# Second buffer for the turned expert activations, with the tensor engine's down-projection and last combine reordered

A Trainium2 kernel in raw Bass, reviewed for correctness before it was run.

## The reference

~~~python
import jax, jax.numpy as jnp
from jax import lax
import numpy as np
D_MODEL = 1024
BATCH = 1
SEQ = 256
DEPTH = 1
MEM_LEN = 256
MOBA_HEAD_DIM = 64
MOBA_HEADS = (D_MODEL // 2) // MOBA_HEAD_DIM
MOBA_WIDTH = MOBA_HEADS * MOBA_HEAD_DIM
MOBA_BLOCK = 256
MOBA_TOPK = 3
MOBA_Q_CHUNK = 16
GDN_HEAD_DIM = 128
GDN_HEADS = (D_MODEL // 2) // GDN_HEAD_DIM
GDN_WIDTH = GDN_HEADS * GDN_HEAD_DIM
GDN_CONV = 4
GDN_CHUNK = 64
MIX_WIDTH = MOBA_WIDTH + GDN_WIDTH
IN_SPLITS = [MOBA_WIDTH, MOBA_WIDTH, MOBA_WIDTH, 3 * GDN_WIDTH, GDN_WIDTH, GDN_HEADS, GDN_HEADS]
IN_PROJ_WIDTH = sum(IN_SPLITS)
XATTN_HEADS = 4
XATTN_HEAD_DIM = 128
XATTN_WIDTH = XATTN_HEADS * XATTN_HEAD_DIM
N_EXPERTS = 32
TOP_K = 4
D_FF_EXPERT = D_MODEL
SWIGLU_LIMIT = 7.0
SWIGLU_ALPHA = 1.702
MOE_BLOCK = 128
RMS_EPS = 1e-6
kernel_name = 'hybrid_moba_gdn_moe_block'
def rms_norm(x, g):
    xf = x.astype(jnp.float32)
    y = xf * lax.rsqrt(jnp.mean(xf * xf, axis=-1, keepdims=True) + RMS_EPS)
    return (y * g.astype(jnp.float32)).astype(x.dtype)
def l2norm(x):
    xf = x.astype(jnp.float32)
    return (xf * lax.rsqrt(jnp.sum(xf * xf, axis=-1, keepdims=True) + RMS_EPS)).astype(x.dtype)
def split_last(t, sizes):
    return jnp.split(t, np.cumsum(sizes)[:-1].tolist(), axis=-1)
def moba_attention(q, k, v):
    B, S, H, d = q.shape
    s_pad = -(-S // MOBA_BLOCK) * MOBA_BLOCK
    pad = ((0, 0), (0, s_pad - S), (0, 0), (0, 0))
    q, k, v = (jnp.pad(t, pad).transpose(0, 2, 1, 3) for t in (q, k, v))
    nb = s_pad // MOBA_BLOCK
    k_sel_n = min(MOBA_TOPK, nb)
    k_blk = k.reshape(B, H, nb, MOBA_BLOCK, d)
    v_blk = v.reshape(B, H, nb, MOBA_BLOCK, d)
    k_mean = jnp.mean(k_blk.astype(jnp.float32), axis=3)
    gate = jnp.einsum('bhsd,bhnd->bhsn', q.astype(jnp.float32), k_mean)
    q_blk = jnp.arange(s_pad) // MOBA_BLOCK
    past = jnp.arange(nb)[None, :] < q_blk[:, None]
    gate = jnp.where(past[None, None], gate, -jnp.inf)
    _, sel_idx = lax.top_k(gate, k_sel_n)
    sel_valid = jnp.arange(k_sel_n)[None, :] < q_blk[:, None]
    scale = d ** -0.5
    b_ix = jnp.arange(B)[:, None, None, None]
    h_ix = jnp.arange(H)[None, :, None, None]
    def chunk_attend(c):
        start = c * MOBA_Q_CHUNK
        q_c = lax.dynamic_slice_in_dim(q, start, MOBA_Q_CHUNK, axis=2)
        sel_c = lax.dynamic_slice_in_dim(sel_idx, start, MOBA_Q_CHUNK, axis=2)
        valid_c = lax.dynamic_slice_in_dim(sel_valid, start, MOBA_Q_CHUNK, axis=0)
        blk = start // MOBA_BLOCK
        k_own = lax.dynamic_index_in_dim(k_blk, blk, axis=2, keepdims=False)
        v_own = lax.dynamic_index_in_dim(v_blk, blk, axis=2, keepdims=False)
        k_g = k_blk[b_ix, h_ix, sel_c]
        v_g = v_blk[b_ix, h_ix, sel_c]
        s_sel = jnp.einsum('bhqd,bhqkjd->bhqkj', q_c, k_g).astype(jnp.float32) * scale
        s_sel = jnp.where(valid_c[None, None, :, :, None], s_sel, -jnp.inf)
        s_sel = s_sel.reshape(B, H, MOBA_Q_CHUNK, k_sel_n * MOBA_BLOCK)
        q_pos = start + jnp.arange(MOBA_Q_CHUNK)
        k_pos = blk * MOBA_BLOCK + jnp.arange(MOBA_BLOCK)
        s_own = jnp.einsum('bhqd,bhjd->bhqj', q_c, k_own).astype(jnp.float32) * scale
        s_own = jnp.where((k_pos[None, :] <= q_pos[:, None])[None, None], s_own, -jnp.inf)
        p = jax.nn.softmax(jnp.concatenate([s_sel, s_own], axis=-1), axis=-1).astype(v.dtype)
        p_sel = p[..., :k_sel_n * MOBA_BLOCK].reshape(B, H, MOBA_Q_CHUNK, k_sel_n, MOBA_BLOCK)
        p_own = p[..., k_sel_n * MOBA_BLOCK:]
        return (jnp.einsum('bhqkj,bhqkjd->bhqd', p_sel, v_g)
                + jnp.einsum('bhqj,bhjd->bhqd', p_own, v_own))
    out = lax.map(chunk_attend, jnp.arange(s_pad // MOBA_Q_CHUNK))
    out = out.transpose(1, 0, 3, 2, 4).reshape(B, s_pad, H, d)
    return out[:, :S]
def causal_short_conv(x, w):
    S = x.shape[1]
    xp = jnp.pad(x, ((0, 0), (GDN_CONV - 1, 0), (0, 0)))
    return sum(w[j] * xp[:, j:j + S] for j in range(GDN_CONV))
def gated_delta_rule(q, k, v, g, beta):
    B, S, H, dk = q.shape
    dv = v.shape[-1]
    out_dtype = v.dtype
    C = GDN_CHUNK
    N = S // C
    f32 = jnp.float32
    def to_chunks(t):
        t = jnp.moveaxis(t.astype(f32), 2, 1)
        return t.reshape(B, H, N, C, *t.shape[3:])
    q, k, v, g, beta = (to_chunks(t) for t in (q, k, v, g, beta))
    q = q * dk ** -0.5
    g = jnp.cumsum(g, axis=-1)
    idx = jnp.arange(C)
    causal = idx[:, None] >= idx[None, :]
    strict = idx[:, None] > idx[None, :]
    decay = jnp.exp(jnp.where(causal, g[..., :, None] - g[..., None, :], -jnp.inf))
    k_beta = k * beta[..., None]
    a_strict = jnp.where(strict, jnp.einsum('bhnid,bhnjd->bhnij', k_beta, k) * decay, 0.0)
    rhs = jnp.concatenate([v * beta[..., None], k_beta * jnp.exp(g)[..., None]], axis=-1)
    uw = lax.linalg.triangular_solve(a_strict + jnp.eye(C, dtype=f32), rhs,
                                     left_side=True, lower=True, unit_diagonal=True)
    u, w = uw[..., :dv], uw[..., dv:]
    qk = jnp.einsum('bhnid,bhnjd->bhnij', q, k) * decay
    g_last = g[..., -1]
    q_dec = q * jnp.exp(g)[..., None]
    k_dec = k * jnp.exp(g_last[..., None] - g)[..., None]
    xs = tuple(jnp.moveaxis(t, 2, 0) for t in (u, w, qk, q_dec, k_dec, g_last))
    def step(state, inp):
        u_n, w_n, qk_n, qd_n, kd_n, gl_n = inp
        v_new = u_n - jnp.einsum('bhck,bhkv->bhcv', w_n, state)
        o_n = (jnp.einsum('bhck,bhkv->bhcv', qd_n, state)
               + jnp.einsum('bhij,bhjv->bhiv', qk_n, v_new))
        state = state * jnp.exp(gl_n)[..., None, None] + jnp.einsum('bhck,bhcv->bhkv', kd_n, v_new)
        return state, o_n
    _, o = lax.scan(step, jnp.zeros((B, H, dk, dv), f32), xs)
    o = o.transpose(1, 0, 3, 2, 4).reshape(B, S, H, dv)
    return o.astype(out_dtype)
def gated_deltanet(qkv, z, b, a, conv_w, A_log, dt_bias, norm_g):
    B, S, _ = qkv.shape
    qkv = jax.nn.silu(causal_short_conv(qkv, conv_w))
    q, k, v = (t.reshape(B, S, GDN_HEADS, GDN_HEAD_DIM) for t in jnp.split(qkv, 3, axis=-1))
    q, k = l2norm(q), l2norm(k)
    beta = jax.nn.sigmoid(b.astype(jnp.float32))
    g = -jnp.exp(A_log.astype(jnp.float32)) * jax.nn.softplus(a.astype(jnp.float32) + dt_bias.astype(jnp.float32))
    o = gated_delta_rule(q, k, v, g, beta)
    o = rms_norm(o, norm_g) * jax.nn.silu(z).reshape(B, S, GDN_HEADS, GDN_HEAD_DIM)
    return o.reshape(B, S, GDN_WIDTH)
def parallel_mixer(h, w_in, conv_w, A_log, dt_bias, gdn_norm_g, moba_norm_g, w_out):
    B, S, _ = h.shape
    proj = h @ w_in
    mq, mk, mv, gqkv, gz, gb, ga = split_last(proj, IN_SPLITS)
    heads = lambda t: t.reshape(B, S, MOBA_HEADS, MOBA_HEAD_DIM)
    o_moba = moba_attention(heads(mq), heads(mk), heads(mv)).reshape(B, S, MOBA_WIDTH)
    o_moba = rms_norm(o_moba, moba_norm_g)
    o_gdn = gated_deltanet(gqkv, gz, gb, ga, conv_w, A_log, dt_bias, gdn_norm_g)
    return jnp.concatenate([o_moba, o_gdn], axis=-1) @ w_out
def memory_cross_attention(h, m, w_q, w_kv, w_o):
    B, S, _ = h.shape
    M = m.shape[1]
    q = (h @ w_q).reshape(B, S, XATTN_HEADS, XATTN_HEAD_DIM)
    k, v = (t.reshape(B, M, XATTN_HEADS, XATTN_HEAD_DIM) for t in jnp.split(m @ w_kv, 2, axis=-1))
    s = jnp.einsum('bshd,bmhd->bhsm', q, k).astype(jnp.float32) * XATTN_HEAD_DIM ** -0.5
    p = jax.nn.softmax(s, axis=-1).astype(v.dtype)
    o = jnp.einsum('bhsm,bmhd->bshd', p, v).reshape(B, S, XATTN_WIDTH)
    return o @ w_o
def moe_ffn(h, router_w, router_b, w_gate_up, b_gate_up, w_down, b_down):
    B, S, D = h.shape
    T = B * S
    hf = h.reshape(T, D)
    logits = (hf @ router_w + router_b).astype(jnp.float32)
    top_logits, top_idx = lax.top_k(logits, TOP_K)
    gates = jax.nn.softmax(top_logits, axis=-1).astype(h.dtype)
    n_rows = T * TOP_K
    flat_e = top_idx.reshape(-1)
    flat_tok = jnp.arange(n_rows, dtype=jnp.int32) // TOP_K
    flat_gate = gates.reshape(-1)
    order = jnp.argsort(flat_e)
    e_sorted = flat_e[order]
    counts = jnp.bincount(flat_e, length=N_EXPERTS)
    padded = (counts + MOE_BLOCK - 1) // MOE_BLOCK * MOE_BLOCK
    group_start = jnp.cumsum(counts) - counts
    padded_end = jnp.cumsum(padded)
    padded_start = padded_end - padded
    dest = padded_start[e_sorted] + (jnp.arange(n_rows) - group_start[e_sorted])
    n_blocks = -(-n_rows // MOE_BLOCK) + N_EXPERTS
    R = n_blocks * MOE_BLOCK
    row_tok = jnp.zeros((R,), jnp.int32).at[dest].set(flat_tok[order])
    row_gate = jnp.zeros((R,), h.dtype).at[dest].set(flat_gate[order])
    block_expert = jnp.minimum(
        jnp.searchsorted(padded_end, jnp.arange(n_blocks) * MOE_BLOCK, side='right'), N_EXPERTS - 1)
    x_rows = hf[row_tok].reshape(n_blocks, MOE_BLOCK, D)
    def expert_block(args):
        xb, e = args
        gu = xb @ w_gate_up[e] + b_gate_up[e]
        gate, up = gu[..., :D_FF_EXPERT], gu[..., D_FF_EXPERT:]
        gate = jnp.minimum(gate, SWIGLU_LIMIT)
        up = jnp.clip(up, -SWIGLU_LIMIT, SWIGLU_LIMIT)
        act = (up + 1.0) * gate * jax.nn.sigmoid(SWIGLU_ALPHA * gate)
        return act @ w_down[e] + b_down[e]
    y_rows = lax.map(expert_block, (x_rows, block_expert))
    y = jnp.zeros_like(hf).at[row_tok].add(y_rows.reshape(R, D) * row_gate[:, None])
    return y.reshape(B, S, D)
def setup_inputs(seed: int = 0) -> dict:
    key = jax.random.key(seed)
    ks = jax.random.split(key, 32)
    f32 = jnp.float32
    nrm = lambda k, shape, s: jax.random.normal(k, shape, f32) * s
    gain = lambda k, n: 1.0 + 0.01 * jax.random.normal(k, (DEPTH, n), f32)
    L = DEPTH
    dt = jnp.exp(jax.random.uniform(ks[6], (L, GDN_HEADS), f32, np.log(1e-3), np.log(1e-1)))
    return {
        'x': nrm(ks[0], (BATCH, SEQ, D_MODEL), 1.0),
        'mem': nrm(ks[1], (BATCH, MEM_LEN, D_MODEL), 1.0),
        'norm_mix_g': gain(ks[2], D_MODEL),
        'w_in': nrm(ks[3], (L, D_MODEL, IN_PROJ_WIDTH), D_MODEL ** -0.5),
        'gdn_conv_w': nrm(ks[4], (L, GDN_CONV, 3 * GDN_WIDTH), GDN_CONV ** -0.5),
        'gdn_A_log': jnp.log(jax.random.uniform(ks[5], (L, GDN_HEADS), f32, 1.0, 16.0)),
        'gdn_dt_bias': dt + jnp.log(-jnp.expm1(-dt)),
        'gdn_norm_g': gain(ks[7], GDN_HEAD_DIM),
        'moba_norm_g': gain(ks[8], MOBA_WIDTH),
        'w_out': nrm(ks[9], (L, MIX_WIDTH, D_MODEL), MIX_WIDTH ** -0.5),
        'norm_xattn_g': gain(ks[10], D_MODEL),
        'norm_mem_g': gain(ks[11], D_MODEL),
        'xattn_w_q': nrm(ks[12], (L, D_MODEL, XATTN_WIDTH), D_MODEL ** -0.5),
        'xattn_w_kv': nrm(ks[13], (L, D_MODEL, 2 * XATTN_WIDTH), D_MODEL ** -0.5),
        'xattn_w_o': nrm(ks[14], (L, XATTN_WIDTH, D_MODEL), XATTN_WIDTH ** -0.5),
        'norm_ffn_g': gain(ks[15], D_MODEL),
        'router_w': nrm(ks[16], (L, D_MODEL, N_EXPERTS), D_MODEL ** -0.5),
        'router_b': nrm(ks[17], (L, N_EXPERTS), 0.01),
        'w_gate_up': nrm(ks[18], (L, N_EXPERTS, D_MODEL, 2 * D_FF_EXPERT), D_MODEL ** -0.5),
        'b_gate_up': nrm(ks[19], (L, N_EXPERTS, 2 * D_FF_EXPERT), 0.01),
        'w_down': nrm(ks[20], (L, N_EXPERTS, D_FF_EXPERT, D_MODEL), D_FF_EXPERT ** -0.5),
        'b_down': nrm(ks[21], (L, N_EXPERTS, D_MODEL), 0.01),
        'final_norm_g': 1.0 + 0.01 * jax.random.normal(ks[22], (D_MODEL,), f32),
    }
def reference(x, mem, norm_mix_g, w_in, gdn_conv_w, gdn_A_log, gdn_dt_bias, gdn_norm_g,
              moba_norm_g, w_out, norm_xattn_g, norm_mem_g, xattn_w_q, xattn_w_kv, xattn_w_o,
              norm_ffn_g, router_w, router_b, w_gate_up, b_gate_up, w_down, b_down, final_norm_g):
    for l in range(DEPTH):
        x = x + parallel_mixer(rms_norm(x, norm_mix_g[l]), w_in[l], gdn_conv_w[l], gdn_A_log[l],
                               gdn_dt_bias[l], gdn_norm_g[l], moba_norm_g[l], w_out[l])
        x = x + memory_cross_attention(rms_norm(x, norm_xattn_g[l]), rms_norm(mem, norm_mem_g[l]),
                                       xattn_w_q[l], xattn_w_kv[l], xattn_w_o[l])
        x = x + moe_ffn(rms_norm(x, norm_ffn_g[l]), router_w[l], router_b[l], w_gate_up[l],
                        b_gate_up[l], w_down[l], b_down[l])
    return rms_norm(x, final_norm_g)
_drawn_inputs = setup_inputs
def setup_inputs(seed=0):
    import zlib
    import numpy as np
    out = dict(_drawn_inputs(seed))
    spreads = {}
    factors = {'gdn_norm_g': 5.091,
     'moba_norm_g': 2.737,
     'norm_xattn_g': 8.0,
     'norm_mem_g': 8.0,
     'b_gate_up': 64.0,
     'b_down': 64.0,
     'final_norm_g': 180.434,
     'norm_ffn_g': 8.0,
     'router_b': 27.005}
    for name, (base, spread) in spreads.items():
        noise = np.random.default_rng([zlib.crc32(name.encode()), seed]).standard_normal(out[name].shape)
        drawn = base * np.exp(spread * noise) if base else spread * noise
        out[name] = __import__('jax').numpy.asarray(drawn.astype(out[name].dtype))
    for name, factor in factors.items():
        out[name] = (out[name] * factor).astype(out[name].dtype)
    return out
~~~

## The kernel before

This version passed the check below.

Parts that the change does not touch are left out, as marked.

~~~python
from contextlib import ExitStack
import numpy as np
import concourse.bass as bass
from concourse import mybir
F32 = mybir.dt.float32
BF16 = mybir.dt.bfloat16
I32 = mybir.dt.int32
U32 = mybir.dt.uint32
ALU = mybir.AluOpType
ACT = mybir.ActivationFunctionType
AX = mybir.AxisListType
P = 128
HALF = 64
D_MODEL = 1024
SEQ = 256
TILES = SEQ // P
KB = D_MODEL // P
GH = 4
MH = 8
MHD = 64
LEVELS = 6
E = 32
TOPK = 4
SLOTS = 64
PASSES = SEQ // SLOTS
PAIRS = E // 2
RING = 6
SLOT = 4096
PAIR_CHUNKS = 12
LONE_PLACES = [6, 7, 8]
TWIN_PLACES = [(1, 2), (3, 4), (5, 0)]
LONE_CHUNKS = {0: 0, 3: 1, 4: 2, 7: 3}
TWIN_CHUNKS = {1: 0, 5: 1, 8: 2, 10: 3}
TURN_PAIRS = 3
TURN_USES = 4
BY_HALVES = 4
TURNS = 3
FIRST_LOADS = [(0, 1), (0, 2), (0, 5), (0, 6), (0, 0), (0, 8), (0, 3), (0, 4), (0, 9), (0, 7), (0, 10), (0, 11),
               (1, 0), (1, 3), (1, 1), (1, 2)]
EPS = 1e-6
NEG = -1.0e30
LIMIT = 7.0
GATHER_BANK, GATED_BANK, GATE_BANK, UP_BANK, ACT_T_BANK, Y_BANK = (0, 5), 6, (1, 3), (2, 4), (0, 5), 6
COMBINE_BANK = {1: 1, 0: 3}
ALPHA = 1.702
W_ORDER = ["gdn_k", "gdn_q", "gdn_v", "mem_k", "moba_v", "moba_q", "moba_k", "gdn_z", "mem_v",
           "out_a", "out_b", "x_q", "x_o"]
PRE = len(W_ORDER)
ROWS = {"mix": 0, "mem": 8, "xattn": 16, "ffn": 24, "moba": 32, "gdn": 36, "conv": 37}
N_ROWS = 37 + 4 * 12
EARLY = [("const_cols", 3), ("x_T0", 0), ("x_T1", 1), ("gdn_k", 2), ("gdn_ba", 3), ("gdn_q", 0), ("mem_T0", 1),
         ("tok_k", 3), ("mem_T1", 2), ("gdn_v", 3), ("tok_q", 1), ("cum_g", 2), ("row_g", 0), ("mem_k", 2),
         ("k_T", 1), ("q_T", 0), ("kk", 1), ("qk", 0), ("tok_v", 3)]
MIDDLE = ["moba_v.0", "swap1", "moba_v.1", "solve_T1", "moba_v.2", "swap2", "moba_v.3", "solve_T2",
# ... lines 55 to 60 left out
LATE = ["mix_out0", "mix_out1", "x_hT0", "x_q0", "x_hT1", "x_q1", "x_score0", "x_score1", "x_probs_T0", "x_pv0",
        "x_out0", "x_probs_T1", "x_pv1", "x_out1", "f_T0", "logits0", "f_T1", "logits1", "slots", "count"]
def lay_out_jobs():
    jobs, chain = list(EARLY), 1
    for name in MIDDLE:
        base, _, quarter = name.partition(".")
        if quarter:
            if quarter == "0":
                jobs.append((base, 3))
        elif base.startswith(("score", "probs_T", "pv")):
            jobs.append((base, 2))
        else:
            jobs.append((base, chain % 2))
            chain += 1
    jobs += [(name, (n + 2) % 4) for n, name in enumerate(LATE)]
# ... lines 76 to 80 left out
JOBS = lay_out_jobs()
def bass_hybrid_block(nc, x, mem, norm_mix_g, w_in, gdn_conv_w, gdn_A_log, gdn_dt_bias, gdn_norm_g,
                      moba_norm_g, w_out, norm_xattn_g, norm_mem_g, xattn_w_q, xattn_w_kv, xattn_w_o,
                      norm_ffn_g, router_w, router_b, w_gate_up, b_gate_up, w_down, b_down, final_norm_g, out):
    with ExitStack() as ctx:
        sems = {}
        def S(name):
            if name not in sems:
                sems[name] = ctx.enter_context(nc.semaphore(name))
            return sems[name]
        ring = ctx.enter_context(nc.sbuf_tensor("ring", [P, RING * SLOT], F32))
        work = ctx.enter_context(nc.sbuf_tensor("work", [P, 27136], F32))
        small = ctx.enter_context(nc.sbuf_tensor("small", [P, 1440], F32))
        def area(at, *dims):
# ... lines 95 to 100 left out
            return v
        X, HT, M1, M2, M3, TOK, ZZ = 0, 2048, 4096, 8192, 10240, 13312, 16384
        QKT, MQ, MK, MV, OM, KM, VM, PP, PT = 17408, 18432, 20480, 21504, 22528, 23552, 24576, 25600, 26368
        x_sb = area(X, TILES, D_MODEL)
        hT = area(HT, KB, SEQ)
        oT = area(HT, KB, SEQ)
        mem_sb = area(M1, TILES, D_MODEL)
        memT = area(M1 + 2048, KB, SEQ)
        a_mat = area(M1, 8, P)
        ba_parts = area(KM, SEQ)
        w_ba = area(PT, KB, 32)
        level_l = area(M1 + 1024, 8, P)
        inv = area(M3, 8, P)
        inv_T = area(TOK, 8, P)
        decay_T = area(MK, 8, P)
        decay = area(OM, 8, P)
        u_sb = area(M1, 8, P)
        w_T = area(M1 + 1024, 8, P)
        square = area(M2, 16, P)
        g_rep = area(M2, 8, P)
        kbg = area(M2, 8, P)
        k_dec = area(M2 + 1024, 8, P)
        xn = area(M3, TILES, D_MODEL)
        conv = area(M3, 12, SEQ)
        k_T = area(M3, 8, P)
        q_T = area(M3 + 1024, 8, P)
        swap = area(M3 + 2048, 8, P)
        state = area(M3 + 2048, 4, P)
        o_tmp = area(M3 + 2560, 4, P)
        tok = area(TOK, 24, P)
        tok_k, tok_q, tok_v = tok[:, 0:8, :], tok[:, 8:16, :], tok[:, 16:24, :]
        o_gdn = tok_q
        rows = area(ZZ, P)
        z_sb = area(ZZ, 8, P)
        qk_T = area(QKT, 8, P)
        mq_T = area(MQ, 4, SEQ)
        mk_T = area(MK, 4, SEQ)
        mv_sb = area(MV, TILES, 512)
        o_moba = area(OM, TILES, 512)
        km_T = area(KM, 4, SEQ)
        vm_sb = area(VM, TILES, 512)
        m_p = area(PP, 2, 384)
        m_pT = area(PT, 2, 384)
        xq_T = area(MK, 4, SEQ)
        x_p = [area(M2, 4, SEQ), area(M2 + 1024, 4, SEQ)]
        x_pT = area(M1, 8, SEQ)
        bias_raw = area(TOK, 3072)
        bias_hi = work[:, MV:MV + 1536].bitcast(BF16)
        bias_mid = work[:, PP:PP + 1536].bitcast(BF16)
        split = [work[:, MQ + 1024 * s:MQ + 1024 * s + 1024].bitcast(BF16).rearrange("p (a b) -> p a b", b=D_MODEL)
                 for s in range(3)]
        remainder = area(M2, TILES, D_MODEL)
        xg_T = [area(M3 + 512 * s, KB, SLOTS) for s in range(2)]
        act_T = area(M3 + 1024, 4, P)
        gate_sb = area(M3 + 1536, 512)
        up_sb = area(M3 + 2048, 512)
        sig_sb = area(M3 + 2560, 512)
        y_sb = area(HT, 2, 512)
        g_T = area(HT + 1024, 2, SEQ)
        pick_gated = area(HT + 1536, TILES, 3 * SLOTS)
        pick = [work[:, HT + 1920 + 64 * s:HT + 1984 + 64 * s].bitcast(BF16).rearrange("p (a b) -> p a b", b=SLOTS)
                for s in range(2)]
        extra = {6: area(TOK, SLOT), 7: area(M1, SLOT), 8: area(MV + 1536, SLOT)}
        final_gain = area(M2, D_MODEL)
        square_junk = area(M2 + D_MODEL, 2, 512)
        half_of = lambda t, h: x_sb[:, t, 512 * h:512 * h + 512]
        at = [0]
        def tiny(n, dt=F32):
            w = n if dt == F32 or dt == I32 or dt == U32 else (n + 1) // 2
            v = small[:, at[0]:at[0] + w]
            at[0] += w
            return v if dt == F32 else v.bitcast(dt)
        ident = tiny(P)
        cols = tiny(N_ROWS)
        tri = tiny(P)
        causal = tiny(384, BF16).rearrange("p (a b) -> p a b", b=P)
        level_mask = tiny(LEVELS * P, BF16).rearrange("p (a b) -> p a b", b=P)
        fold = tiny(32)
        iota_s = tiny(SLOTS)
        ffn_gain = tiny(KB)
        before = tiny(P, BF16)
        ones = tiny(P, BF16)
        ss, rstd = tiny(TILES), tiny(TILES)
        mem_ss, mem_rstd = tiny(TILES), tiny(TILES)
# ... lines 185 to 218 left out
        def idx_tiles():
            b = M2
            return (work[:, b:b + 128].bitcast(I32), work[:, b + 128:b + 129].bitcast(I32),
                    work[:, b + 256:b + 384].bitcast(I32), work[:, b + 384:b + 390].bitcast(I32),
                    work[:, b + 400:b + 406].bitcast(I32), area(b + 512, P), area(b + 640, 6), area(b + 650, 6))
        ps = ctx.enter_context(nc.psum_tensor("ps", [P, 4096], F32))
        def bank(b):
            return ps[:, 512 * b:512 * b + 512]
        def pair(name):
# ... lines 228 to 265 left out
        def place(s):
            return slot(s) if s < RING else extra[s]
        def uses_before_experts(s):
            return len(range(s, PRE, RING)) if s < RING else 0
        def chunk_place(i, c):
            if c in LONE_CHUNKS:
                n = len(LONE_CHUNKS) * i + LONE_CHUNKS[c]
                return LONE_PLACES[n % 3], n // 3, False
            second = c not in TWIN_CHUNKS
            n = len(TWIN_CHUNKS) * i + TWIN_CHUNKS[c - second]
# ... lines 276 to 301 left out
        def _(sp):
# ... lines 303 to 313 left out
            for name, src in (("mix", row(norm_mix_g)), ("mem", row(norm_mem_g)), ("xattn", row(norm_xattn_g)),
                              ("ffn", row(norm_ffn_g)), ("moba", row(moba_norm_g)), ("gdn", gdn_norm_g),
                              ("conv", gdn_conv_w[0].rearrange("j (c p) -> (j c) p", p=P))):
                r = ROWS[name]
                sp.dma_start(rows[r:r + src.shape[0], :], src).then_inc(S("rows_loaded"), 16)
            for n, name in enumerate(W_ORDER):
                s = n % RING
# ... lines 321 to 389 left out
            for b in range(4):
                landed = S(f"slot_loaded{s}" if b == 3 else f"piece_loaded{b}")
                sp.dma_start(place(s)[:, D_MODEL * b:D_MODEL * (b + 1)],
                             half_rows(last, 11)[:, D_MODEL * b:D_MODEL * (b + 1)]).then_inc(landed, 16)
            sp.wait_ge(S("count_ready"), 1)
            most = sp.value_load(count_i[0:1, 0:1], min_val=0, max_val=SEQ)
# ... lines 396 to 410 left out
        def _(pool):
# ... lines 412 to 415 left out
            nc.gpsimd.iota(p_row, pattern=[[1, P]], base=0, channel_multiplier=0)
            nc.gpsimd.iota(p_col, pattern=[[0, 1]], base=0, channel_multiplier=1).then_inc(S("indices_ready"), 1)
            nc.gpsimd.memset(w_ba, 0.0).then_inc(S("w_ba_zeroed"), 1)
            own(pool, nc.gpsimd.memset(tri, 1.0), "pool_step")
            own(pool, nc.gpsimd.affine_select(out=tri, in_=tri, compare_op=ALU.is_ge, fill=0.0, base=0,
                                              pattern=[[1, P]], channel_multiplier=-1), "pool_step")
            nc.gpsimd.memset(tri[0:HALF, HALF:P], 0.0).then_inc(S("tri_ready"), 1)
            own(pool, nc.gpsimd.memset(causal, 0.0), "pool_step")
            for b in (0, 2):
# ... lines 425 to 427 left out
            nc.gpsimd.iota(iota_s, pattern=[[1, SLOTS]], base=0, channel_multiplier=0,
                           allow_small_or_imprecise_dtypes=True).then_inc(S("iota_ready"), 1)
            own(pool, nc.gpsimd.memset(before, 1.0), "pool_step")
            nc.gpsimd.affine_select(out=before, in_=before, compare_op=ALU.is_gt, fill=0.0, base=0,
# ... lines 432 to 434 left out
            nc.gpsimd.iota(iota_e, pattern=[[1, E]], base=0, channel_multiplier=0,
                           allow_small_or_imprecise_dtypes=True).then_inc(S("iota_e_ready"), 1)
            pool.wait_ge(S("iota_e_ready"), 1)
            for s in range(3):
                nc.gpsimd.iota(part_no[32 * s:32 * s + 32], pattern=[[0, 1]], base=0, channel_multiplier=1,
                               allow_small_or_imprecise_dtypes=True).then_inc(S("part_no_ready"), 1)
                pool.wait_ge(S("part_no_ready"), s + 1)
        @block.scalar
        def _(act):
# ... lines 444 to 471 left out
            act.wait_ge(S("ba_parts"), 1)
            nc.scalar.copy(ba_parts, pair("gdn_ba")[:, 0:SEQ]).then_inc(S("ba_parts_moved"), 1)
            silu_conv(0, "gdn_k")
            filled(act, "gdn_ba")
# ... lines 476 to 508 left out
            for name in MIDDLE:
                base = name.partition(".")[0]
                if name.startswith("score"):
                    moba_probs(int(name[-1]))
                elif name.startswith("probs_T"):
                    filled(act, name)
                    drain_done(nc.scalar.copy(m_pT, halves(name)[:, :, 0:384]), name)
                elif name.startswith("swap"):
                    evacuate(name, swap, blocks(name))
                elif name == "moba_v.3":
                    evacuate(base, mv_sb, halves(base))
                elif name == "moba_q.3":
                    evacuate(base, mq_T, pair(base).rearrange("p (b n) -> p b n", n=SEQ))
                elif name == "moba_k.3":
                    evacuate(base, mk_T, pair(base).rearrange("p (b n) -> p b n", n=SEQ))
                elif name == "gdn_z.3":
                    filled(act, base)
                    drain_done(nc.scalar.activation(z_sb, blocks(base), ACT.Silu), base)
                elif name == "u":
                    evacuate("u", u_sb, blocks("u"))
# ... lines 529 to 550 left out
            act.wait_ge(S("bias_loaded"), 96)
            nc.scalar.copy(bias_hi[0:96, :], bias_raw[0:96, :]).then_inc(S("bias_high"), 1)
            for t in range(TILES):
                drained(act, f"mix_out{t}")
                squares(x_sb, xn[:, t, :], ss, t, "x1_squared")
                root(by_tile(rstd, t), "x1_mean", t + 1, "x1_root")
                if t == 0:
                    act.wait_ge(S("bias_rest"), 1)
                    nc.scalar.copy(bias_mid[0:96, :], bias_raw[0:96, :]).then_inc(S("bias_mid"), 1)
                    act.wait_ge(S("bias_mid"), 1)
                    nc.scalar.copy(bias_hi[32:64, :], bias_mid[32:64, :]).then_inc(S("bias_placed"), 1)
                    act.wait_ge(S("bias_rest"), 2)
                    nc.scalar.copy(bias_hi[64:96, :], bias_raw[64:96, :]).then_inc(S("biases_ready"), 1)
            load_table(ACT.Exp)
            for t in range(TILES):
# ... lines 566 to 569 left out
                sc = pair(f"x_score{t}").rearrange("p (b n) -> p b n", n=SEQ)
                for h in range(GH):
                    last = nc.scalar.activation(x_p[t][:, h, :], sc[:, h, :], ACT.Exp,
                                                bias=x_bias[:, 4 * t + h:4 * t + h + 1], scale=P ** -0.5,
                                                accum_out=x_sum[:, 4 * t + h:4 * t + h + 1])
                drain_done(last, f"x_score{t}")
            load_table(ACT.Sqrt)
            for t in range(TILES):
                evacuate(f"x_pv{t}", oT[:, 0:4, t * P:(t + 1) * P], blocks(f"x_pv{t}")[:, 0:4, :])
            def split_high(t):
                act.wait_ge(S("x2_normed"), t + 1)
                nc.scalar.copy(split[0][:, t, :], xn[:, t, :]).then_inc(S("split_high"), 1)
            def split_mid(t):
                act.wait_ge(S("split_rest"), t + 1)
                nc.scalar.copy(split[1][:, t, :], remainder[:, t, :]).then_inc(S("split_mid"), 1)
            def top_exp(t):
                act.wait_ge(S("top_bias_ready"), t + 1)
                nc.scalar.activation(top_e[:, t, 0:TOPK], top8[:, t, 0:TOPK], ACT.Exp, bias=top_bias[:, t:t + 1],
                                     accum_out=top_s[:, t:t + 1]).then_inc(S("top_exp"), 1)
            for t in range(TILES):
                drained(act, f"x_out{t}")
                squares(x_sb, xn[:, t, :], ss, t, "x2_squared")
                root(by_tile(rstd, t), "x2_mean", t + 1, "x2_root")
                if t == 0:
                    split_high(0)
            split_mid(0)
            split_high(1)
            top_exp(0)
            split_mid(1)
            top_exp(1)
            def expert(n, b):
                act.wait_ge(S("gate_clipped"), n)
                nc.scalar.activation(sig_sb, gate_sb, ACT.Sigmoid, scale=ALPHA).then_inc(S("gate_sigmoid"), 1)
                act.wait_ge(S("act_T_filled"), n + 1)
                nc.scalar.copy(act_T, bank(b).rearrange("p (b n) -> p b n", n=P)).then_inc(S("act_T_ready"), 1)
            def move_y(rows, after, name):
                act.wait_ge(S("down_filled"), after)
                nc.scalar.copy(y_sb[rows, 0, :], bank(Y_BANK)[rows]).then_inc(S(name), 1)
            def expert_pairs(base):
                with act.Fori(0, PAIRS - 1) as i:
                    expert(act.snap(base + 2 * i + 1), ACT_T_BANK[0])
                    m = act.snap(base + 2 * i + 2)
                    expert(m, ACT_T_BANK[1])
                    move_y(slice(0, P), m, "y0_ready")
                n, m = act.snap(base + E - 1), act.snap(base + E)
                expert(n, ACT_T_BANK[0])
                expert(m, ACT_T_BANK[1])
                move_y(slice(0, HALF), n, "y_early")
                move_y(slice(HALF, P), m, "y0_ready")
            act.wait_ge(S("split_low"), TILES)
            act.dma_start(final_gain, final_norm_g.partition_broadcast(P)).then_inc(S("final_gain_loaded"), 16)
            act.sem_inc(S("y0_ready"), 1)
            act.wait_ge(S("count_ready"), 1)
            most = act.value_load(count_i[0:1, 0:1], min_val=0, max_val=SEQ)
            expert_pairs(0)
            with act.If(most > SLOTS):
                with act.Fori(1, PASSES) as r:
                    with act.If(most > r * SLOTS):
                        expert_pairs(r * E)
            load_table(ACT.Sqrt)
            def half_squares(t, h, n):
                act.wait_ge(S("x3_half"), n)
                if n > 2:
                    act.wait_ge(S("x3_squared"), n - 2)
                nc.scalar.activation(square_junk[:, h, :], half_of(t, h), ACT.Square,
                                     accum_out=half_ss[:, 2 * t + h:2 * t + h + 1]).then_inc(S("x3_squared"), 1)
            def tile_root(t, n, squared):
                act.wait_ge(S("x3_bias"), n)
                act.wait_ge(S("x3_squared"), squared)
                nc.scalar.activation(by_tile(rstd, t), half_ss[:, 2 * t + 1:2 * t + 2], ACT.Sqrt,
                                     scale=1.0 / D_MODEL, bias=half_bias[:, t:t + 1]).then_inc(S("x3_root"), 1)
            half_squares(1, 0, 1)
            half_squares(1, 1, 2)
            half_squares(0, 0, 3)
            tile_root(1, 1, 2)
            half_squares(0, 1, 4)
            tile_root(0, 2, 4)
        @block.vector
        def _(v):
# ... lines 649 to 656 left out
            def tile_mean(t, tag):
                mean(ss[:, t:t + 1], rstd[:, t:t + 1], D_MODEL, f"{tag}_squared", t + 1, f"{tag}_mean")
            def tile_normed(t, tag):
                invert(rstd[:, t:t + 1], f"{tag}_root", t + 1)
# ... lines 661 to 678 left out
            gained_T("x_T1", hT, 1, "mix")
            mean(mem_ss, mem_rstd, D_MODEL, "mem_squared", TILES, "mem_mean")
            invert(mem_rstd, "mem_root")
            normalise(mem_sb, mem_sb, mem_rstd, "memn_ready")
# ... lines 683 to 697 left out
            def convolve(n, name):
                filled(v, name)
                src = pair(name).rearrange("p (b n) -> p b n", n=SEQ)
                for j in (3, 2, 1, 0):
                    back = 3 - j
                    for b in range(4):
# ... lines 704 to 707 left out
                        if j == 3:
                            ins = nc.vector.tensor_scalar(dst, src[:, b, :], w, None, ALU.mult)
                        else:
                            ins = nc.vector.scalar_tensor_tensor(dst, src[:, b, 0:SEQ - back], w, dst,
                                                                 ALU.mult, ALU.add)
                        if b == 3 and j > 0:
                            step(ins)
                        elif b == 3:
# ... lines 716 to 1035 left out
            def swiglu(k, n):
# ... lines 1037 to 1048 left out
                nc.vector.tensor_tensor(up_sb, up_sb, sig_sb, ALU.mult).then_inc(S("act_ready"), 1)
            def add_combined(before):
                for k, t in enumerate((1, 0)):
                    v.wait_ge(S("combine_filled"), 2 * before + k + 1)
                    b = COMBINE_BANK[t]
                    nc.vector.tensor_tensor(x_sb[:, t, :], x_sb[:, t, :], ps[:, 512 * b:512 * b + 1024],
                                            ALU.add).then_inc(S("combined"), 1)
                    v.wait_ge(S("combined"), 2 * before + k + 2)
            def pair_of_experts(r, i, before, n, m, last, open_ended=False):
                v.wait_ge(S("gated_T_filled"), before + 1)
                nc.vector.tensor_copy(g_T, bank(GATED_BANK).rearrange("p (a b) -> p a b", b=SEQ)) \
                    .then_inc(S("gated_T_ready"), 1)
# ... lines 1061 to 1065 left out
                if last:
                    v.wait_ge(S("down_filled"), n)
                    nc.vector.tensor_copy(y_sb[HALF:P, 1, :], bank(Y_BANK + 1)[HALF:P]).then_inc(S("y_early"), 1)
                rows_left = slice(0, HALF) if last else slice(0, P)
                v.wait_ge(S("down_filled"), m)
                nc.vector.tensor_copy(y_sb[rows_left, 1, :], bank(Y_BANK + 1)[rows_left]).then_inc(S("y_ready"), 1)
                if not open_ended:
                    add_combined(before)
# ... lines 1074 to 1078 left out
            def move_slots(r):
                v.wait_ge(S("expert_stepped"), PAIRS * r + PAIRS)
                nc.vector.tensor_scalar(slot_m, slot_m, float(SLOTS), None, ALU.subtract) \
                    .then_inc(S("slots_moved"), 1)
            def expert_pass(r, before_gates, first_one=False):
                first = E * r
                nc.vector.memset(expert_no[0:96], 0.0).then_inc(S("expert_reset"), 1)
# ... lines 1086 to 1136 left out
        def _(pe):
# ... lines 1138 to 1386 left out
            def x_out(t, between):
# ... lines 1388 to 1391 left out
                for n in range(2 * GH):
                    half, h = n // GH, n % GH
                    if n in between:
                        between[n](1)
                    last = nc.tensor.matmul(halves(name)[:, half, :], oT[:, h, t * P:(t + 1) * P],
                                            wv[:, h, 512 * half:512 * half + 512],
                                            start=(h == 0), stop=(h == GH - 1))
# ... lines 1399 to 1401 left out
            def router_logits(t):
# ... lines 1403 to 1405 left out
                for k in range(KB):
                    last = nc.tensor.matmul(pair(name)[:, 0:E], hT[:, k, t * P:(t + 1) * P], router_sb[:, k, :],
                                            start=(k == 0), stop=(k == KB - 1))
                fill_done(last, name)
# ... lines 1410 to 1435 left out
            take(pe, "slots")
            mm(pair("slots")[:, 0:E], before, chosen_b[:, 0, :])
            nc.tensor.matmul(pair("slots")[:, E:2 * E], ones, chosen_b[:, 0, :], start=True, stop=False)
            fill_done(nc.tensor.matmul(pair("slots")[:, E:2 * E], before, chosen_b[:, 1, :],
                                       start=False, stop=True), "slots")
            take(pe, "count")
            for t in range(TILES):
                last = nc.tensor.matmul(pair("count")[:, 0:E], ones, chosen_b[:, t, :],
                                        start=(t == 0), stop=(t == TILES - 1))
            fill_done(last, "count")
# ... lines 1446 to 1448 left out
            def gather(k, n):
                dst = bank(GATHER_BANK[k])
                for b, columns in enumerate([slice(j, 256, 2) for j in range(2)]
                                            + [slice(256 + j, 768, 4) for j in range(4)]
                                            + [slice(768 + j, 1024, 2) for j in range(2)]):
                    for s in range(3):
                        for t in range(TILES):
                            last = nc.tensor.matmul(dst[:, SLOTS * b:SLOTS * b + SLOTS],
                                                    split[s][:, t, columns],
                                                    pick[k][:, t, :],
                                                    start=(s == 0 and t == 0), stop=(s == 2 and t == TILES - 1))
                last.then_inc(S("gather_filled"), 1)
            low, high = slice(0, HALF), slice(HALF, P)
            def chunk_landed(s, loads, turned16):
                if loads is not None:
                    pe.wait_ge(S(f"slot_loaded{s}"), turned16 + 16 * (loads + 1))
                return place(s)
            def quad_columns(v, q):
                part = v[:, D_MODEL * (q // 2):D_MODEL * (q // 2 + 1)].rearrange("p (a h j) -> p h a j", h=2, j=4)
                return part[:, q % 2]
            def gate_up(k, chunk, turned16):
                for q, (b, p) in enumerate(((GATE_BANK[k], low), (GATE_BANK[k], high),
                                            (UP_BANK[k], low), (UP_BANK[k], high))):
                    nc.tensor.matmul(bank(b)[p], choose[0:96, k, :], quad_columns(bias_hi[0:96], q),
                                     start=True, stop=False)
                for c in range(4):
                    s, use = chunk(4 * k + c)
                    w = chunk_landed(s, use, turned16).rearrange("p (k n) -> p k n", n=2 * D_MODEL)
                    for kk in range(2):
                        kb = 2 * c + kk
                        for q, (b, p) in enumerate(((GATE_BANK[k], low), (GATE_BANK[k], high),
                                                    (UP_BANK[k], low), (UP_BANK[k], high))):
                            last = nc.tensor.matmul(bank(b)[p], xg_T[k][:, kb, :], quad_columns(w[:, kk, :], q),
                                                    start=False, stop=(kb == KB - 1))
                    if c < 3:
                        last.then_inc(S(f"slot_free{s}"), 1)
                last.then_inc(S("gate_up_filled"), 1)
                return s
            def gate_up_done(n, s):
                pe.wait_ge(S("gate_up_filled"), n)
                pe.sem_inc(S(f"slot_free{s}"), 1)
            def act_turned(k, n):
                pe.wait_ge(S("act_ready"), n)
                for b in range(4):
                    last = turn("", bank(ACT_T_BANK[k])[:, P * b:P * b + P], up_sb[:, b:512:4])
                last.then_inc(S("act_T_filled"), 1)
            def down_bias(k):
                places = ((0, low), (1, high)) if k == 0 else ((0, high), (1, low))
                for q, (y, p) in enumerate(places):
                    nc.tensor.matmul(bank(Y_BANK + y)[p], choose[0:96, k, :],
                                     bias_hi[0:96, 2048 + 512 * q:2560 + 512 * q], start=True, stop=False)
            def down(k, c, chunk, turned16, pieces=False):
                places = ((0, low), (1, high)) if k == 0 else ((0, high), (1, low))
                s, use = chunk(8 + 2 * k + c)
                if not pieces:
                    chunk_landed(s, use, turned16)
                w = place(s).rearrange("p (k n) -> p k n", n=D_MODEL)
                for b in range(4):
                    if pieces and b < 3:
                        pe.wait_ge(S(f"piece_loaded{b}"), 16)
                    elif pieces:
                        chunk_landed(s, use, turned16)
                    for q, (y, p) in enumerate(places):
                        last = nc.tensor.matmul(bank(Y_BANK + y)[p], act_T[:, b, HALF * c:HALF * c + HALF],
                                                w[:, b, 512 * q:512 * q + 512],
                                                start=False, stop=(c == 1 and b == 3))
                if c == 1:
                    last.then_inc(S("down_filled"), 1)
                else:
                    last.then_inc(S(f"slot_free{s}"), 1)
                return s
            def down_done(n, s):
                pe.wait_ge(S("down_filled"), n)
                pe.sem_inc(S(f"slot_free{s}"), 1)
            def combine(t, q, rows, start, stop):
                return nc.tensor.matmul(bank(COMBINE_BANK[t] + q), g_T[rows, q, P * t:P * t + P], y_sb[rows, q, :],
                                        start=start, stop=stop)
            def pair_of_experts(r, i, before, n, m, chunk, turned16, final=False, pieces=False):
                pe.wait_ge(S("gathered"), E * r + 2 * i + 1)
                pe.wait_ge(S("expert_chosen"), E * r + 2 * i + 2)
                pe.wait_ge(S("combined"), 2 * before + 1)
                s = gate_up(0, chunk, turned16)
                pe.wait_ge(S("gated_picked"), PAIRS * r + i + 1)
                pe.wait_ge(S("y0_ready"), before + 1)
                pe.wait_ge(S("y_ready"), before + 1)
                for o in range(2):
                    for t in range(TILES):
                        last = turn("", bank(GATED_BANK)[:, SEQ * o + P * t:SEQ * o + P * t + P],
                                    pick_gated[:, t, HALF * o:HALF * o + P])
                last.then_inc(S("gated_T_filled"), 1)
                gate_up_done(n, s)
                pe.wait_ge(S("gathered"), E * r + 2 * i + 2)
                s = gate_up(1, chunk, turned16)
                act_turned(0, n)
                gate_up_done(m, s)
                pe.wait_ge(S("gated_T_ready"), before + 1)
                down_bias(0)
                pe.wait_ge(S("act_T_ready"), n)
                down(0, 0, chunk, turned16)
                s = down(0, 1, chunk, turned16)
                act_turned(1, m)
                down_bias(1)
                down_done(n, s)
                pe.wait_ge(S("act_T_ready"), m)
                down(1, 0, chunk, turned16)
                if final:
                    pe.wait_ge(S("y_early"), 2 * r + 2)
                    for t in (1, 0):
                        combine(t, 0, low, True, False)
                        combine(t, 1, high, True, False)
                s = down(1, 1, chunk, turned16, pieces)
                down_done(m, s)
                for t in (1, 0):
                    if t == 1:
                        pe.wait_ge(S("y0_ready"), before + 2)
                    if final:
                        if t == 1:
                            pe.wait_ge(S("y_ready"), before + 2)
                        combine(t, 0, high, False, True)
                        last = combine(t, 1, low, False, True)
                    else:
                        combine(t, 0, slice(0, P), True, True)
                        if t == 1:
                            pe.wait_ge(S("y_ready"), before + 2)
                        last = combine(t, 1, slice(0, P), True, True)
                    last.then_inc(S("combine_filled"), 1)
                if not final:
                    pe.wait_ge(S("picked"), PAIRS * r + i + 2)
                    gather(0, 0)
                    gather(1, 0)
            def begin_pass(r):
                pe.wait_ge(S("picked"), PAIRS * r + 1)
                gather(0, 0)
                gather(1, 0)
            def first_pass():
                begin_pass(0)
                drained(pe, "count")
                pe.wait_ge(S("count_ready"), 1)
                pe.wait_ge(S("biases_ready"), 1)
                for i in range(BY_HALVES):
                    pair_of_experts(0, i, i, 2 * i + 1, 2 * i + 2, lambda c: first_pass_chunk(i, c), 0)
                with pe.Fori(0, TURNS) as rev:
                    turned16 = pe.snap(rev * (16 * TURN_USES))
                    for q in range(BY_HALVES, BY_HALVES + TURN_PAIRS):
                        i = pe.snap(rev * TURN_PAIRS + q)
                        pair_of_experts(0, i, i, pe.snap(2 * i + 1), pe.snap(2 * i + 2),
                                        lambda c: first_pass_chunk(q, c), turned16)
                for i in range(PAIRS - TURN_PAIRS, PAIRS):
                    pair_of_experts(0, i, i, 2 * i + 1, 2 * i + 2, lambda c: first_pass_chunk(i, c), 0,
                                    final=(i == PAIRS - 1), pieces=(i == PAIRS - 1))
            def later_pass(r):
                begin_pass(r)
                done = pe.snap((r - 1) * PAIRS)
                with pe.Fori(0, PAIRS - 1) as i:
                    pair_of_experts(r, i, pe.snap(r * PAIRS + i), pe.snap(r * E + 2 * i + 1),
                                    pe.snap(r * E + 2 * i + 2), later_pass_chunk, pe.snap(done * 32 + 32 * i))
                i = PAIRS - 1
                pair_of_experts(r, i, pe.snap(r * PAIRS + i), pe.snap(r * E + 2 * i + 1), pe.snap(r * E + 2 * i + 2),
                                later_pass_chunk, pe.snap(done * 32 + 32 * i), final=True)
            pe.sem_inc(S("act_T_filled"), 1)
            first_pass()
# ... lines 1610 to 1614 left out
_INS = ["x", "mem", "norm_mix_g", "w_in", "gdn_conv_w", "gdn_A_log", "gdn_dt_bias", "gdn_norm_g", "moba_norm_g",
        "w_out", "norm_xattn_g", "norm_mem_g", "xattn_w_q", "xattn_w_kv", "xattn_w_o", "norm_ffn_g", "router_w",
        "router_b", "w_gate_up", "b_gate_up", "w_down", "b_down", "final_norm_g"]
_OUTS = [((1, SEQ, D_MODEL), "float32")]
def kernel(**inputs):
    import concourse.bacc as bacc
    from concourse.bass_utils import run_bass_kernel_spmd
    nc = bacc.Bacc("TRN2", target_bir_lowering=False, num_devices=1)
    arrays, args = {}, []
    for name in _INS:
        a = np.ascontiguousarray(inputs[name])
        arrays[f"in_{name}"] = a
        args.append(nc.dram_tensor(f"in_{name}", a.shape, mybir.dt.from_np(a.dtype), kind="ExternalInput").ap())
    for i, (shape, dtype) in enumerate(_OUTS):
        args.append(nc.dram_tensor(f"out_{i}", shape, mybir.dt.from_np(np.dtype(dtype)), kind="ExternalOutput").ap())
# ... lines 1630 to 1633 left out
~~~

## The change

The activations of a pair's two experts get separate SBUF buffers, so the second expert's transposes need not wait until the first expert's down projection has read the shared one. The tensor engine can then issue those transposes between the two halves of the first down projection, and the scalar engine's copy out of PSUM overlaps the remaining matmuls. In the last pair of a pass, the early half-row combine is kept only for token tile 1 and moves behind the final down projection. A new semaphore separates its two row halves.

~~~diff
--- before.py
+++ after.py
@@ -150,9 +150,9 @@
         split = [work[:, MQ + 1024 * s:MQ + 1024 * s + 1024].bitcast(BF16).rearrange("p (a b) -> p a b", b=D_MODEL)
                  for s in range(3)]
         remainder = area(M2, TILES, D_MODEL)
         xg_T = [area(M3 + 512 * s, KB, SLOTS) for s in range(2)]
-        act_T = area(M3 + 1024, 4, P)
+        act_T = [area(M3 + 1024, 4, P), area(M2 + D_MODEL, 4, P)]
         gate_sb = area(M3 + 1536, 512)
         up_sb = area(M3 + 2048, 512)
         sig_sb = area(M3 + 2560, 512)
         y_sb = area(HT, 2, 512)
@@ -596,25 +596,25 @@
             split_high(1)
             top_exp(0)
             split_mid(1)
             top_exp(1)
-            def expert(n, b):
+            def expert(n, k):
                 act.wait_ge(S("gate_clipped"), n)
                 nc.scalar.activation(sig_sb, gate_sb, ACT.Sigmoid, scale=ALPHA).then_inc(S("gate_sigmoid"), 1)
                 act.wait_ge(S("act_T_filled"), n + 1)
-                nc.scalar.copy(act_T, bank(b).rearrange("p (b n) -> p b n", n=P)).then_inc(S("act_T_ready"), 1)
+                nc.scalar.copy(act_T[k], bank(ACT_T_BANK[k]).rearrange("p (b n) -> p b n", n=P)).then_inc(S("act_T_ready"), 1)
             def move_y(rows, after, name):
                 act.wait_ge(S("down_filled"), after)
                 nc.scalar.copy(y_sb[rows, 0, :], bank(Y_BANK)[rows]).then_inc(S(name), 1)
             def expert_pairs(base):
                 with act.Fori(0, PAIRS - 1) as i:
-                    expert(act.snap(base + 2 * i + 1), ACT_T_BANK[0])
+                    expert(act.snap(base + 2 * i + 1), 0)
                     m = act.snap(base + 2 * i + 2)
-                    expert(m, ACT_T_BANK[1])
+                    expert(m, 1)
                     move_y(slice(0, P), m, "y0_ready")
                 n, m = act.snap(base + E - 1), act.snap(base + E)
-                expert(n, ACT_T_BANK[0])
-                expert(m, ACT_T_BANK[1])
+                expert(n, 0)
+                expert(m, 1)
                 move_y(slice(0, HALF), n, "y_early")
                 move_y(slice(HALF, P), m, "y0_ready")
             act.wait_ge(S("split_low"), TILES)
             act.dma_start(final_gain, final_norm_g.partition_broadcast(P)).then_inc(S("final_gain_loaded"), 16)
@@ -1508,9 +1508,9 @@
                         pe.wait_ge(S(f"piece_loaded{b}"), 16)
                     elif pieces:
                         chunk_landed(s, use, turned16)
                     for q, (y, p) in enumerate(places):
-                        last = nc.tensor.matmul(bank(Y_BANK + y)[p], act_T[:, b, HALF * c:HALF * c + HALF],
+                        last = nc.tensor.matmul(bank(Y_BANK + y)[p], act_T[k][:, b, HALF * c:HALF * c + HALF],
                                                 w[:, b, 512 * q:512 * q + 512],
                                                 start=False, stop=(c == 1 and b == 3))
                 if c == 1:
                     last.then_inc(S("down_filled"), 1)
@@ -1544,34 +1544,27 @@
                 pe.wait_ge(S("gated_T_ready"), before + 1)
                 down_bias(0)
                 pe.wait_ge(S("act_T_ready"), n)
                 down(0, 0, chunk, turned16)
+                act_turned(1, m)
                 s = down(0, 1, chunk, turned16)
-                act_turned(1, m)
                 down_bias(1)
                 down_done(n, s)
                 pe.wait_ge(S("act_T_ready"), m)
                 down(1, 0, chunk, turned16)
+                s = down(1, 1, chunk, turned16, pieces)
+                down_done(m, s)
                 if final:
                     pe.wait_ge(S("y_early"), 2 * r + 2)
-                    for t in (1, 0):
-                        combine(t, 0, low, True, False)
-                        combine(t, 1, high, True, False)
-                s = down(1, 1, chunk, turned16, pieces)
-                down_done(m, s)
+                    combine(1, 0, low, True, False)
+                    combine(1, 1, high, True, False).then_inc(S("combine_begun"), 1)
+                    pe.wait_ge(S("combine_begun"), r + 1)
                 for t in (1, 0):
-                    if t == 1:
-                        pe.wait_ge(S("y0_ready"), before + 2)
-                    if final:
+                    parts = ((0, high), (1, low)) if final and t == 1 else ((0, slice(0, P)), (1, slice(0, P)))
+                    for q, rows in parts:
                         if t == 1:
-                            pe.wait_ge(S("y_ready"), before + 2)
-                        combine(t, 0, high, False, True)
-                        last = combine(t, 1, low, False, True)
-                    else:
-                        combine(t, 0, slice(0, P), True, True)
-                        if t == 1:
-                            pe.wait_ge(S("y_ready"), before + 2)
-                        last = combine(t, 1, slice(0, P), True, True)
+                            pe.wait_ge(S("y_ready" if q else "y0_ready"), before + 2)
+                        last = combine(t, q, rows, not (final and t == 1), True)
                     last.then_inc(S("combine_filled"), 1)
                 if not final:
                     pe.wait_ge(S("picked"), PAIRS * r + i + 2)
                     gather(0, 0)
~~~

## The check

The check is the build for the chip, then a run in the instruction-level simulator with its race detector on. The run must end, and the outputs must be finite and agree with the reference within bounds. The ways it can end:

A. it passes
B. a data race: two accesses to the same memory (SBUF, PSUM or DRAM) that nothing orders, a PSUM bank conflict among them
C. a semaphore race: a wait that different increments can meet, or an increment or clear that is not ordered with a wait and can change what the wait sees
D. deadlock or hang: instructions wait on each other for ever, whether the build finds the cycle, the simulator stops, or the run times out
E. NaN or inf turns up in an output or on the way
F. wrong values: finite, but they differ from the reference by more than the check allows
G. a read of memory that was never written or still holds another tile's data, or an access out of bounds
H. the build refuses the kernel: no space, an operand or instruction that the hardware rules do not allow, or a check of the builder such as low-precision accumulation
I. the chip stops the program with an error

## The review, before the run

**New buffer `area(M2 + D_MODEL, 4, P)`.** It covers columns 9216–9728 of `work`. Other names lie near it, among them these three.
- `remainder` (8192–10240) is last used for the split. The scalar engine passes `act.wait_ge(S("split_low"), TILES)` before any expert, so both tiles have been consumed before the first copy into `act_T[1]`.
- `final_gain` ends at 9216 and only touches the buffer's edge.
- `square_junk[:, 0, :]` has exactly the same columns. It is written after all expert passes, once `x3_half` is met. That follows the vector engine's add of the last combine, which follows `combine_filled`. The tensor engine issues that combine after `down(1, 1, ...)`, so its reads of `act_T[1]` are finished.

The extra weight places (13312–17408, 4096–8192, 23040–27136) miss the buffer. `x_p[1]` and `k_dec` are older tenants, gone before `remainder`.

**Reuse of each activation buffer.**
- The scalar engine writes `act_T[k]` after `act_T_filled >= n + 1`. The tensor engine raises that in `act_turned`.
- `act_T[1]` for expert m may now be written while `down(0, 1)` reads `act_T[0]`; the two are disjoint.
- The next pair's write to `act_T[0]` needs the next `act_turned(0, ...)`, issued after both halves of the first down projection. The same holds for `act_T[1]` one pair later.
- With a single buffer the move would race; with two it does not.

**Deadlock from the earlier `act_turned(1, m)`.** It waits for `act_ready` m.
- This needs `gate_up_filled` m, already issued, and the scalar sigmoid for m. That sigmoid follows the copy for n, which depends on `act_turned(0, n)`.
- The vector engine's visible wait on `down_filled` n sits in its `if last:` block, after the omitted lines. The second `swiglu` must be in those lines, because the following wait on `down_filled` m depends on it.
- A wait on `down_filled` n hidden in front of that `swiglu` would close a cycle. Nothing there would need one.

**PSUM.**
- The moved transposes write bank 5, while the open down groups are in banks 6 and 7. No start flag touches an open group.
- Bank 5's gather output was consumed before `gate_up(1)` by the `gathered` wait.
- The next gather into bank 5 follows the `act_T_ready` m wait.
- Combine banks 1–4 had their gate and up values read before `act_ready` n and m.

**Last combine.** This deserves the least trust.
- For tile 1, `combine(1, 0, low)` starts bank 1 and `combine(1, 1, high)` starts bank 2. The complementary rows then accumulate with start False.
- Different row tiles of one tiling mode must not write one bank and quadrant at the same time. By the Trainium skill's TensorE page, matmuls complete in program order, so `combine_begun` on the second covers the first. The wait for `r + 1` then holds the accumulating pair.
- The semaphore rises once per pass: wait 1 in pass 0, then 2, 3, 4.
- Tile 0 is now a plain full-row combine with start True. Tile 1 has already waited for `y_early`, `y0_ready` and `y_ready`, so all of `y_sb` is there.
- The early combines may now overlap the late moves of `y_sb`. They read rows 0–63 of half 0 and rows 64–127 of half 1, while the moves write the opposite rows. No byte is shared.

**Counts.**
- `combine_filled` still rises twice per pair, tile 1 first, matching `2 * before + k + 1`.
- `act_T_filled`, `act_T_ready`, `down_filled` and `slot_free` keep their numbers and order.
- Weight chunks are consumed as 8, 9, 10, 11, as before.
- `y_early` is still waited at `2 * r + 2`, with one increment each from scalar and vector.

**Non-final pairs.** `y0_ready` gates half 0 and `y_ready` gates half 1 of tile 1, as before; tile 0 needs no new wait.

**Build and numerics.** Shapes of `act_T[k]` are unchanged. One semaphore is added; the total is not visible. The same products are summed, so rounding barely moves. `act_T[1]` is fully written before it is read.

Chances: A 86%, B 5%, C 1%, D 3%, E 0.5%, F 1.5%, G 1%, H 1.5%, I 0.5%.

Forecast: A.

## The result

The version passed the check.

## An earlier try

An earlier version of this change failed with a data race:

~~~text
PsumBankConflict: PSUM bank conflict (core 0): PE WRITE(ps) and the earlier PE WRITE(ps) both use PSUM bank 1, partitions 0-31, and nothing orders them: the earlier instruction is PE instruction #4338 and engine PE is only synchronized with PE instructions through #4337. PSUM collision: two Tensor Engine matmuls from different row tiles (stationary operands at SBUF partitions 0 and 64, tiling mode 64x128) write the same PSUM bank quadrant (partitions 0-127 and 0-127) without ordering. The PE array runs different row tiles of one tiling mode concurrently; on trn2 this is NRT error 1004 (PSUM_COLLISION) at 4 or more fp32 columns per matmul and silently wrong sums at 1-2 columns. Order the two with a semaphore wait, or put them on different banks. (neuron-cc's scheduler fences such pairs, in a pass concourse does not run; Tile serializes the accesses to each PSUM bank.)
Prior Instruction I-5514 :  PE Matmult wait:S[y_early]>=2 out=[dt.float32@ps_set+512:[[4096, 128], [1, 512]]] in=[dt.float32@work_set+2048:[[27136, 64], [1, 512]], dt.float32@work_set+3200:[[27136, 64], [1, 128]]] start_tensor_calc=True stop_tensor_calc=False tile_size=(64, 128) tile_position=(0, 0) 
[cut]
~~~

From that version to this one:

~~~diff
--- before.py
+++ after.py
@@ -1547,36 +1547,29 @@
                 down(0, 0, chunk, turned16)
                 act_turned(1, m)
                 s = down(0, 1, chunk, turned16)
                 down_bias(1)
                 down_done(n, s)
                 pe.wait_ge(S("act_T_ready"), m)
                 down(1, 0, chunk, turned16)
                 s = down(1, 1, chunk, turned16, pieces)
                 down_done(m, s)
+                if final:
+                    pe.wait_ge(S("y_early"), 2 * r + 2)
+                    combine(1, 0, low, True, False)
+                    combine(1, 1, high, True, False).then_inc(S("combine_begun"), 1)
+                    pe.wait_ge(S("combine_begun"), r + 1)
                 for t in (1, 0):
-                    if final:
+                    parts = ((0, high), (1, low)) if final and t == 1 else ((0, slice(0, P)), (1, slice(0, P)))
+                    for q, rows in parts:
                         if t == 1:
-                            pe.wait_ge(S("y_early"), 2 * r + 2)
-                        combine(t, 0, low, True, False)
-                        combine(t, 1, high, True, False)
-                    if t == 1:
-                        pe.wait_ge(S("y0_ready"), before + 2)
-                    if final:
-                        if t == 1:
-                            pe.wait_ge(S("y_ready"), before + 2)
-                        combine(t, 0, high, False, True)
-                        last = combine(t, 1, low, False, True)
-                    else:
-                        combine(t, 0, slice(0, P), True, True)
-                        if t == 1:
-                            pe.wait_ge(S("y_ready"), before + 2)
-                        last = combine(t, 1, slice(0, P), True, True)
+                            pe.wait_ge(S("y_ready" if q else "y0_ready"), before + 2)
+                        last = combine(t, q, rows, not (final and t == 1), True)
                     last.then_inc(S("combine_filled"), 1)
                 if not final:
                     pe.wait_ge(S("picked"), PAIRS * r + i + 2)
                     gather(0, 0)
                     gather(1, 0)
             def begin_pass(r):
                 pe.wait_ge(S("picked"), PAIRS * r + 1)
                 gather(0, 0)
                 gather(1, 0)
~~~

## Which parts matter

Each of these was run through the same check:

- the change without its part at lines 154 to 154 (from `act_T = area(M3 + 1024, 4, P)`) of the kernel before: was refused by the build ("AssertionError: tensor_copy partition size mismatch: AP[0] has 4 partitions, AP[1] has 128 partitions /   line 442, in bass_hybrid_block: @block.scalar /   line 624, in _: expert_pairs(0)")
- the change without its part at lines 1548 to 1573 (from `s = down(0, 1, chunk, turned16)`) of the kernel before: passed the check

## Why

**The last combine of a pass.** This place had already failed once.

- With `COMBINE_BANK = {1: 1, 0: 3}`, tile 1 accumulates in banks 1 and 2. `combine(1, 0, low, True, False)` starts bank 1 from rows 0–63. Later `combine(1, 0, high, ...)` adds rows 64–127 to the same bank. These are two row tiles that write one bank.
- The earlier try's report shows the pair. The prior instruction waits for `S[y_early]>=2`, which is `2 * r + 2` at r = 0. Its output is `ps_set+512`, bank 1. Its stationary operand is at `work_set+3200`, which is g_T's base 3072 plus P * 1, so tile 1 and half 0.
- Between the two, that version waited only on `y0_ready` and `y_ready`. The scalar engine raises the first and the vector engine the second after moving parts of `y_sb`, and those moves wait on `down_filled`, not on the low-row combine. The waits therefore said nothing about the combine in bank 1.

In the kernel before, no separate fence was needed. `s = down(1, 1, chunk, turned16, pieces)` and `down_done(m, s)` stood between the two row halves. The wait on `down_filled` was met by a matmul issued after the low-row combines, so it also covered them. Moving the down projection ahead of the combines took that fence away.

The version that passed restores it. `.then_inc(S("combine_begun"), 1)` is on the second early combine, and `pe.wait_ge(S("combine_begun"), r + 1)` precedes the accumulating ones. One increment per pass meets waits 1, 2, 3, 4. Without the wait nothing shown would order the two row tiles, as in the earlier try; that was not run.

Tile 0 no longer has two row tiles. `not (final and t == 1)` gives it a full-row start, after tile 1 has waited for all of `y_sb`. The earlier try split tile 0 too, with no wait between the halves. Whether that pair would also have been reported was not run.

**The second activation buffer.**

- The scalar engine copies after `act.wait_ge(S("act_T_filled"), n + 1)`. In the old order `act_turned(1, m)` followed both halves of the first down projection, so that wait also meant the shared buffer had been read.
- In the new order `act_turned(1, m)` precedes `down(0, 1, ...)`, so the copy for m may run during that read. It goes to `act_T[1]` while the read is from `act_T[0]`.
- The new order with one shared buffer should race; this was not run. The run without line 154 does not test it. `act_T[k]` on a single view indexes away the partition dimension, and the build refused it ("4 partitions" against 128).

**Columns 9216–9728 of `work`.**

- The scalar engine passes `act.wait_ge(S("split_low"), TILES)` before any expert. The increments of `split_low` are in lines left out; the pass shows no race with `remainder`.
- `square_junk[:, 0, :]` has the same columns. The scalar engine writes it only after `move_y(slice(HALF, P), m, "y0_ready")`, which itself waits on `down_filled` m, raised by the last matmul that reads `act_T[1]`.
- The run without lines 1548 to 1573 kept both buffers with the old order and passed, so the placement holds without the reordering.

**The earlier transposes.** They write bank 5, and the open down groups are in banks 6 and 7. The pass shows that `act_ready` m arrives without a cycle.

**Not settled.** No run separates the moved `act_turned` from the changed combine. Nothing shown says whether the check's data entered the later passes, so the waits with r above 0 rest on the count alone.

## On a chip

The pass shows an order but no timing: the run printed does not say whether the earlier transposes save time on a chip. By the Trainium skill's PSUM page, two row tiles of one tiling mode that write one bank and quadrant together give an error or silently wrong sums, so the chip depends on the `combine_begun` wait as the simulator does. That one increment covers both early combines because matmuls complete in program order, a measured property that the review already takes from the skill.

## The review in hindsight

The forecast was right, and the deciding step was the one under "This deserves the least trust". The review saw that complementary rows accumulate into banks 1 and 2, that different row tiles of one tiling mode must not write one bank and quadrant at the same time, and that `combine_begun` with the wait for `r + 1` holds the second pair. The earlier try, which had no such wait, failed on those row tiles in bank 1.

Two arguments could have been tighter. The review did not say what ordered the row halves before the change: the down projection and `down_done(m, s)` between them, which the reordering moved in front of both. Naming that lost fence explains why a new semaphore was needed at all.

For `square_junk` the review went through `x3_half`, whose producer is in lines left out. A shorter proof was in view: the scalar engine's own `act.wait_ge(S("down_filled"), after)` in the last `move_y` already orders its later write after the reads of `act_T[1]`.

The statement that a single buffer would race follows from the code, but it was not run.

## What to carry to other kernels

When work is moved on one engine, list what the moved instructions' waits ordered in passing, and check that something still orders it. Here a down projection issued between two row tiles that accumulate in one PSUM bank, with the waits that depend on its completion, had been the fence between them. For matmuls of different row tiles of one tiling mode that write one bank and quadrant, check that between them stands an explicit drain, or a wait that cannot be met before the earlier matmul is complete, whether by its own increment or by that of a matmul issued after it; a wait on another engine's progress does not serve unless that progress depends on such a completion.
